# A change to a kernel

A Trainium2 kernel in raw Bass. Each change is traced through the code before it is run; then its result is given, and at the end why.

## The inputs

From the reference program:

~~~python
D_MODEL = 1024
BATCH = 1
SEQ = 256
DEPTH = 2
N_HEADS = 8
HEAD_DIM = 64
ATTN_WIDTH = 512
ROPE_DIM = 16
ROPE_THETA = 500000.0
IDX_HEADS = 8
IDX_DIM = 32
IDX_ROPE_DIM = 8
TOPK_MAX = 256
Q_BLOCK = 128
POOL_GROUPS = 4
POOL_GROUP_DIM = 128
POOL_WIDTH = 512
POOL_WINDOWS = (2, 4, 8, 16)
D_FF = 2816
N_EXPERTS = 8
TOP_K_EXPERTS = 2
D_FF_EXPERT = 3584
N_DENSE = (DEPTH + 1) // 2
N_MOE = DEPTH // 2
EPS = 1e-6
IN_SPLIT_SIZES = (ATTN_WIDTH, ATTN_WIDTH, ATTN_WIDTH, IDX_HEADS * IDX_DIM, IDX_DIM, IDX_HEADS, POOL_WIDTH, D_MODEL, D_MODEL)
IN_WIDTH = 4392
kernel_name = 'hybrid_dsa_pool_moe_block'
_drawn_inputs = setup_inputs
def setup_inputs(seed: int = 0) -> dict:
    key = jax.random.key(seed)
    ks = jax.random.split(key, 20)
    def nrm(k, shape, scale):
        return jax.random.normal(k, shape, jnp.float32) * scale
    return {
        'x': nrm(ks[0], (BATCH, SEQ, D_MODEL), 1.0),
        'mix_norm': 1.0 + nrm(ks[1], (DEPTH, D_MODEL), 0.02),
        'w_in': nrm(ks[2], (DEPTH, D_MODEL, IN_WIDTH), D_MODEL ** -0.5),
        'q_norm': 1.0 + nrm(ks[3], (DEPTH, HEAD_DIM), 0.02),
        'k_norm': 1.0 + nrm(ks[4], (DEPTH, HEAD_DIM), 0.02),
        'w_pool': nrm(ks[5], (DEPTH, POOL_GROUPS, POOL_GROUP_DIM, POOL_GROUP_DIM), POOL_GROUP_DIM ** -0.5),
        'pool_scale': 1.0 + nrm(ks[6], (DEPTH, POOL_WIDTH), 0.1),
        'w_attn_proj': nrm(ks[7], (DEPTH, ATTN_WIDTH, D_MODEL), ATTN_WIDTH ** -0.5),
        'w_pool_proj': nrm(ks[8], (DEPTH, POOL_WIDTH, D_MODEL), POOL_WIDTH ** -0.5),
        'w_out': nrm(ks[9], (DEPTH, D_MODEL, D_MODEL), D_MODEL ** -0.5),
        'ffn_norm': 1.0 + nrm(ks[10], (DEPTH, D_MODEL), 0.02),
        'dense_w1': nrm(ks[11], (N_DENSE, D_MODEL, D_FF), D_MODEL ** -0.5),
        'dense_w3': nrm(ks[12], (N_DENSE, D_MODEL, D_FF), D_MODEL ** -0.5),
        'dense_w2': nrm(ks[13], (N_DENSE, D_FF, D_MODEL), D_FF ** -0.5),
        'moe_router': nrm(ks[14], (N_MOE, D_MODEL, N_EXPERTS), D_MODEL ** -0.5),
        'moe_w1': nrm(ks[15], (N_MOE, N_EXPERTS, D_MODEL, D_FF_EXPERT), D_MODEL ** -0.5),
        'moe_w3': nrm(ks[16], (N_MOE, N_EXPERTS, D_MODEL, D_FF_EXPERT), D_MODEL ** -0.5),
        'moe_w2': nrm(ks[17], (N_MOE, N_EXPERTS, D_FF_EXPERT, D_MODEL), D_FF_EXPERT ** -0.5),
    }
def setup_inputs(seed=0):
    import zlib
    import numpy as np
    out = dict(_drawn_inputs(seed))
    spreads = {}
    factors = {'q_norm': 4.132, 'k_norm': 2.883}
    for name, (base, spread) in spreads.items():
        noise = np.random.default_rng([zlib.crc32(name.encode()), seed]).standard_normal(out[name].shape)
        drawn = base * np.exp(spread * noise) if base else spread * noise
        out[name] = __import__('jax').numpy.asarray(drawn.astype(out[name].dtype))
    for name, factor in factors.items():
        out[name] = (out[name] * factor).astype(out[name].dtype)
    return out
~~~

## The kernel

This version passes the check below. Parts that the changes do not touch are left out, as marked.

~~~python
from contextlib import ExitStack
import numpy as np
import concourse.bass as bass
from concourse import mybir
F32 = mybir.dt.float32
FR = mybir.dt.float32r
I32 = mybir.dt.int32
U32 = mybir.dt.uint32
ALU = mybir.AluOpType
ACT = mybir.ActivationFunctionType
AX = mybir.AxisListType
P = 128
D = 1024
S = 256
TT = S // P
KC = D // P
HEADS, HD, ROT = 8, 64, 16
AW = HEADS * HD
IH, IDIM, IROT = 8, 32, 8
IDXW = IH * IDIM + IDIM + IH
TOPK = 64
GROUPS = 4
WINDOWS = (2, 4, 8, 16)
FF = 2816
E = 8
FFE = 3584
EPS = 1e-6
NEG = -1e38
MARK = -3e38
MASKED = -1e30
THETA = 500000.0
SLOTS = 4
LOOK = SLOTS
LEAD = 2
FULL = 2048
HALF = 1024
NB_D = FF // 256
NB_E = FFE // 256
KC_D = FF // P
KC_E = FFE // P
ZCOL = [0, 512, 1024, 1832, 2344, 2856, 3368, 3880]
ZQ, ZK, ZV, ZU, ZGA, ZGP = 0, 1, 2, 3, 4, 6
MIX_CHUNKS = 2 + 2 * len(ZCOL) + 4 + 4
DENSE0 = MIX_CHUNKS
LAYER1 = DENSE0 + 2 * NB_D + KC_D
MOE0 = LAYER1 + MIX_CHUNKS
JOB_CHUNKS = 2 * NB_E + KC_E
NJ = 12
C_ID, C_TRI, C_NEG, C_IOTA, C_ONE = 0, 128, 256, 384, 512
C_COS, C_SIN, C_COSI, C_SINI = 640, 656, 672, 680
C_END = 688
def chunk_words(c):
    m = c - (LAYER1 if c >= LAYER1 else 0)
    if m < 2:
        return (KC // 2) * IDXW
    if DENSE0 + 2 * NB_D <= c < LAYER1:
        return HALF
    return FULL
def build(nc, A, out):
    with ExitStack() as ctx:
        def sb(name, shape, dt=F32, where=ctx):
            return where.enter_context(nc.sbuf_tensor(name, shape, dt))
        def sem(name):
            return ctx.enter_context(nc.semaphore(name))
# ... lines 65 to 67 left out
        X = sb("x_residual", [P, TT, D])
# ... lines 69 to 89 left out
        PT = sb("probsT", [P, 2, HEADS, P], F32, mixer)
# ... lines 91 to 93 left out
        L = sb("logits", [P, HEADS, S], F32, att)
# ... lines 95 to 114 left out
        moe = ExitStack()
# ... lines 116 to 121 left out
        yhi, ylo = hThi[:, :, P:S], hTlo[:, :, P:S]
# ... lines 123 to 126 left out
        selT = sb("selectT", [P, S], FR, moe)
# ... lines 128 to 138 left out
        gate = sb("gate", [P, TT, E], F32, moe)
        pm = sb("slot_of_token", [P, TT, E], F32, moe)
        ov = sb("overflow", [P, 4, E], F32, moe)
        tmp8 = sb("routing_tmp", [P, TT, E], F32, moe)
        posj = sb("slot_by_job", [P, TT, NJ], F32, moe)
        gatej = sb("gate_by_job", [P, TT, NJ], F32, moe)
        tabf = sb("job_table_f", [P, 16], F32, moe)
        tabi = sb("job_table", [P, 16], I32, moe)
        moe.close()
        bank = [ctx.enter_context(nc.psum_tensor(f"bank{i}", [P, 512], F32)) for i in range(8)]
        s_x = sem("x_loaded")
# ... lines 150 to 202 left out
        s_flo = sem("ffn_hiddenT_lo")
# ... lines 204 to 212 left out
        s_sel = sem("select_ready")
        s_g = sem("gather_done")
        s_ghi = sem("gather_hi")
        s_glo = sem("gather_lo")
        s_st = sem("selectT_done")
        s_sts = sem("selectT_in_sbuf")
        m_si = sem("moe_silu_done")
        m_hm = sem("moe_hidden_done")
        m_ft = sem("moe_hiddenT_done")
        m_fhi = sem("moe_hiddenT_hi")
        m_flo = sem("moe_hiddenT_lo")
        m_yhi = sem("moe_y_hi")
        m_ylo = sem("moe_y_lo")
        m_sc = sem("moe_scatter_done")
        m_xa = sem("moe_x_added")
        s_dve = sem("dve_step")
        s_act = sem("act_step")
# ... lines 230 to 232 left out
        def _(sp):
            def load(c, parts, dyn=0):
                if not (isinstance(dyn, int) and c < SLOTS):
                    sp.wait_ge(s_lo, dyn * SLOTS + (c - SLOTS + 1))
                for dst, src in parts:
                    sp.dma_start(dst, src).then_inc(s_ld[c % SLOTS], 16)
            def k_halves(c, w, rows, col, width):
                t = raw[:, c % SLOTS, 0:4 * width].rearrange("p (k n) -> p k n", n=width)
                v = w[rows:rows + 512, col:col + width].rearrange("(k p) n -> p k n", p=P)
                return [(t[:, 0:2], v[:, 0:2]), (t[:, 2:4], v[:, 2:4])]
            def up_pair(c, w1, w3, half, col):
                t = raw[:, c % SLOTS, :].rearrange("p (k n) -> p k n", n=512)
                rows = slice(half * 512, half * 512 + 512)
                return [(t[:, :, 256 * j:256 * j + 256],
                         w[rows, col].rearrange("(k p) n -> p k n", p=P)) for j, w in enumerate((w1, w3))]
            def down_row(c, w2, row):
                t = raw[:, c % SLOTS, 0:HALF]
                return [(t[:, 512 * j:512 * j + 512], w2[row, 512 * j:512 * j + 512]) for j in range(2)]
            def mixer_loads(l, c):
# ... lines 252 to 263 left out
                for nh in range(2):
                    for h in range(2):
                        load(c, k_halves(c, A["w_out"][l], 512 * h, 512 * nh, 512))
                        c += 1
            sp.dma_start(X[:], A["x"][0].rearrange("(t p) d -> p t d", p=P)).then_inc(s_x, 16)
            sp.dma_start(cst[:], A["consts"]).then_inc(s_cst, 16)
            for name, r, n in (("mix_norm", 0, 16), ("ffn_norm", 16, 16), ("pool_scale", 32, 8)):
                sp.dma_start(prow[r:r + n, :], A[name].rearrange("l (k p) -> (l k) p", p=P)).then_inc(s_par, 16)
            for j, name in enumerate(("q_norm", "k_norm")):
                v = nrow[:].rearrange("o (l j d) -> o l j d", l=2, j=2)
                for l in range(2):
                    sp.dma_start(v[:, l, j], A[name][l:l + 1, :]).then_inc(s_par, 16)
            for l in range(2):
                base = l * LAYER1
# ... lines 278 to 287 left out
            def up_chunk(m, e, g):
                t = raw8[m % 8].rearrange("p (k n) -> p k n", n=512)
                for j, w in enumerate((w1, w3)):
                    src = w[bass.ds(e * D + (m % 2) * 512, 512), bass.ds(g * 512 + (m % 4 // 2) * 256, 256)]
                    sp.dma_start(t[:, :, 256 * j:256 * j + 256],
                                 src.rearrange("(k p) n -> p k n", p=P)).then_inc(s_ld[m % 8], 16)
            def down_chunk(m, e, g):
                for j in range(2):
                    sp.dma_start(raw8[m % 8][:, 512 * j:512 * j + 512],
                                 w2[bass.ds(e * FFE + g * 512 + (m % 4) * P, P), 512 * j:512 * j + 512]
                                 ).then_inc(s_ld[m % 8], 16)
            def group(load_chunk, i, e, first, g, more=0):
                for k in range(4):
                    sp.wait_ge(s_lo, i * JOB_CHUNKS + more + (MOE0 + first + k - 8 + 1))
                    load_chunk(first + k, e, g)
            def job_loads(i, e):
                with sp.Fori(0, 2) as it:
                    for u in range(2):
                        group(up_chunk, i, e, 8 + 4 * u, it * 2 + (2 + u), it * 8)
                group(up_chunk, i, e, 24, 6)
                group(down_chunk, i, e, 28, 0)
                with sp.Fori(0, 3) as it:
                    for u in range(2):
                        group(down_chunk, i, e, 32 + 4 * u, it * 2 + (1 + u), it * 8)
            def next_job(i, e):
                for g in range(2):
                    group(up_chunk, i, e, JOB_CHUNKS + 4 * g, g)
            for m in range(8):
                if m < 4:
                    sp.wait_ge(s_lo, MOE0 + m - SLOTS + 1)
                elif m == 4:
                    sp.wait_ge(s_xd, 3)
                elif m == 7:
                    sp.wait_ge(s_xrl, 2)
                up_chunk(m, 0, m // 4)
            with sp.Fori(0, E - 1) as i:
                job_loads(i, i)
                next_job(i, i + 1)
            sp.wait_ge(s_tab, 1)
            njobs = sp.value_load(tabi[0:1, 15:16], min_val=E, max_val=NJ - 1)
            with sp.Fori(E - 1, njobs) as i:
# ... lines 329 to 333 left out
            for k in range(SLOTS):
                sp.wait_ge(s_lo, njobs * JOB_CHUNKS + (MOE0 + k - 8 + 1))
                for j in range(2):
                    sp.dma_start(raw8[k][:, 128 * j:128 * j + 128], A["moe_w2"][0, 0, 0:P, 0:P]).then_inc(s_ld[k], 16)
            sp.wait_ge(m_xa, njobs * 4 + LEAD)
            sp.dma_start(out[0].rearrange("(t p) d -> p t d", p=P), X[:]).then_inc(s_out, 16)
            sp.wait_ge(s_out, 16)
        @block.gpsimd
        def _(pool):
            for l in range(2):
                if l:
                    pool.wait_ge(s_xd, 2)
                pool.dma_start(band[:], A["pool_band"]).then_inc(s_pool[0], 16)
                pool.dma_start(wpool[:], A["w_pool"][l].rearrange("g c d -> c g d")).then_inc(s_pool[1], 16)
            pool.wait_ge(s_xd, 3)
            pool.dma_start(wr[:], A["moe_router"][0].rearrange("(k p) e -> p k e", p=P)).then_inc(s_wrl, 16)
        @block.scalar
        def _(act):
            steps = [0]
            def chain(ins):
                steps[0] += 1
                ins.then_inc(s_act, 1)
                act.wait_ge(s_act, steps[0])
            def split(c, n, dyn=0):
                act.wait_ge(s_ld[c % SLOTS], dyn * 32 + 32 * (c // SLOTS + 1))
                if not (isinstance(dyn, int) and c < SLOTS):
                    act.wait_ge(s_use, dyn * SLOTS + (c - SLOTS + 1))
                act.activation(whi[:, c % SLOTS, 0:n], raw[:, c % SLOTS, 0:n], ACT.Copy).then_inc(s_hi, 1)
            def split_m(m, n, dyn):
                act.wait_ge(s_ld[m % 8], dyn * 32 + 32 * (m // 8 + 1 + (MOE0 // SLOTS if m % 8 < 4 else 0)))
                act.wait_ge(s_use, dyn * 8 + (MOE0 + m - SLOTS + 1))
                act.activation(whi[:, m % SLOTS, 0:n], raw8[m % 8][:, 0:n], ACT.Copy).then_inc(s_hi, 1)
            def ahead(c):
                split(c + LOOK, chunk_words(c + LOOK) if c + LOOK < MOE0 else FULL)
            def hT_hi(te, scale0):
                for j in range(4):
                    act.wait_ge(s_tr, 4 * te + j + 1)
                    if scale0 is None:
                        act.activation(hThi[:, 2 * j:2 * j + 2, :], bank[j][:].rearrange("p (k t) -> p k t", t=S),
                                       ACT.Copy).then_inc(s_thi, 1)
                        continue
                    for q in range(2):
                        k = 2 * j + q
                        ins = act.activation(hThi[:, k, :], bank[j][:, q * S:q * S + S], ACT.Copy,
                                             scale=pcol[:, scale0 + k:scale0 + k + 1])
                    ins.then_inc(s_thi, 1)
            def norm(k):
                if k:
                    act.wait_ge(s_xd, k)
                else:
                    act.wait_ge(s_x, 16)
                for t in range(TT):
                    act.activation(xs[:, t, :], X[:, t, :], ACT.Square, accum_out=st[:, 0, t:t + 1]).then_inc(s_sq, 1)
                act.wait_ge(s_ms, k + 1)
                act.activation(st[:, 2, :], st[:, 1, :], ACT.Sqrt).then_inc(s_rms, 1)
# ... lines 389 to 467 left out
            layer(0, 0)
            def silu_d(b, q):
                act.wait_ge(s_use, b * 2 + (DENSE0 + 2))
                for t in range(TT):
                    ins = act.activation(hsD[:, q, t, :], bank[4 + 2 * q + t][:, 0:256], ACT.Silu)
                ins.then_inc(s_si, 1)
            def hid_hi_d(b, q):
                act.wait_ge(s_ft, b + 1)
                act.activation(hidDhi[:, bass.ds(b * 2, 2), :] if not isinstance(b, int) else hidDhi[:, 2 * b:2 * b + 2, :],
                               bank[q][:].rearrange("p (k t) -> p k t", t=S), ACT.Copy).then_inc(s_fhi, 1)
            for b in (0,):
                ahead(DENSE0)
                ahead(DENSE0 + 1)
                silu_d(0, 0)
            with act.Fori(0, 4) as it:
                for u in range(2):
                    c = DENSE0 + 2 + 2 * u
                    split(c + LOOK, FULL, it)
                    hid_hi_d(it * 2 + u, u)
                    split(c + 1 + LOOK, FULL, it)
                    silu_d(it * 2 + (1 + u), 1 - u)
            for b in range(9, NB_D):
                ahead(DENSE0 + 2 * b)
                hid_hi_d(b - 1, (b - 1) % 2)
                ahead(DENSE0 + 2 * b + 1)
                silu_d(b, b % 2)
            hid_hi_d(NB_D - 1, (NB_D - 1) % 2)
            c = DENSE0 + 2 * NB_D
            with act.Fori(0, 4) as it:
                for k in range(SLOTS):
# ... lines 498 to 509 left out
            def gathered_hi(i):
                for j in range(2):
                    act.wait_ge(s_g, i * 2 + (j + 1))
                    for q in range(4):
                        k = 4 * j + q
                        ins = act.activation(hehi[:, k, :], bank[2 + j][:, q * P:q * P + P], ACT.Copy,
                                             scale=pcol[:, 24 + k:25 + k])
                    ins.then_inc(s_ghi, 1)
# ... lines 518 to 520 left out
            with act.Fori(0, njobs) as i:
                j8 = i * (JOB_CHUNKS // 8)
                def silu_m(b, q):
                    act.wait_ge(s_use, i * JOB_CHUNKS + b * 2 + (MOE0 + 2))
                    act.activation(hsM[:, q, :], bank[4 + q][:, 0:256], ACT.Silu).then_inc(m_si, 1)
                def hid_hi_m(b, q):
                    act.wait_ge(m_ft, i * NB_E + b + 1)
                    dst = hidMhi[:, 2 * b:2 * b + 2, :] if isinstance(b, int) else hidMhi[:, bass.ds(b * 2, 2), :]
                    act.activation(dst, bank[q][:, 0:256].rearrange("p (k t) -> p k t", t=P),
                                   ACT.Copy).then_inc(m_fhi, 1)
                def pair(p, n, more=0, dyn=0, first=False):
                    for u in range(2):
                        m = 4 * p + 2 * u + LOOK
                        b = more * 2 + (2 * p + u)
                        split_m(m, n, j8 + dyn)
                        if first and u == 0:
                            act.wait_ge(s_st, i + 1)
                            act.activation(selT[:], bank[1][:, 0:S], ACT.Copy).then_inc(s_sts, 1)
                        else:
                            hid_hi_m(b - 1, 1 - u)
                        split_m(m + 1, n, j8 + dyn)
                        silu_m(b, u)
                pair(0, FULL, first=True)
                with act.Fori(0, 2) as it:
                    pair(1, FULL, it * 2, it)
# ... lines 546 to 566 left out
        def _(pe):
            def three(dst, ahi, alo, bhi, blo, start, stop):
                pe.matmul(dst, ahi, bhi, start=start, stop=False)
                pe.matmul(dst, ahi, blo, start=False, stop=False)
                return pe.matmul(dst, alo, bhi, start=False, stop=stop)
            def weights(c, n, width):
                s = c % SLOTS
                return [t[:, s, 0:n * width].rearrange("p (k n) -> p k n", n=width) for t in (whi, wlo)]
            def chunk(c, dst, ahi, alo, k0, width, start, stop, dyn=0, tiles=TT, n=4):
                pe.wait_ge(s_lo, dyn * SLOTS + c + 1)
                bhi, blo = weights(c, n, width)
                for t in range(tiles):
                    for k in range(n):
                        a = [x[:, k0 + k, t * P:(t + 1) * P] for x in (ahi, alo)]
                        ins = three(dst[t], *a, bhi[:, k, :], blo[:, k, :], start and k == 0, stop and k == n - 1)
                ins.then_inc(s_use, 1)
                return ins
            def transposes_hT(te, src):
                for j in range(4):
                    for q in range(2):
                        for t in range(TT):
                            ins = pe.transpose(bank[j][:, q * S + t * P:q * S + t * P + P], src(2 * j + q, t), ident)
                    ins.then_inc(s_tr, 1)
            def norm_T(k, te):
                pe.wait_ge(s_xs, TT * (k + 1))
                transposes_hT(te, lambda kc, t: xs[:, t, kc * P:kc * P + P])
# ... lines 593 to 708 left out
            def hiddenT_d(b, q):
                pe.wait_ge(s_hm, b + 1)
                for f in range(2):
                    for t in range(TT):
                        ins = pe.transpose(bank[q][:, f * S + t * P:f * S + t * P + P],
                                           hsD[:, q, t, f * P:f * P + P], ident)
                ins.then_inc(s_ft, 1)
            def block_d(b, q, c, dyn, prev=True, prev2=True):
                dst = [bank[4 + 2 * q + t][:] for t in range(TT)]
                chunk(c, dst, hThi, hTlo, 0, 512, True, False, dyn)
                if prev:
                    if prev2:
                        pe.wait_ge(s_flo, b - 2 + LEAD)
                    hiddenT_d(b - 1, 1 - q)
                chunk(c + 1, dst, hThi, hTlo, 4, 512, False, True, dyn)
# ... lines 724 to 728 left out
            for k in range(KC_D):
                c = DENSE0 + 2 * NB_D + k
                pe.wait_ge(s_flo, k // 2 + 1 + LEAD)
                pe.wait_ge(s_lo, c + 1)
                if k == 0:
# ... lines 734 to 752 left out
            pe.matmul(bank[5][:, 2 * E:3 * E], ones, tmp8[:, 0, :], start=True, stop=False)
            pe.matmul(bank[5][:, 2 * E:3 * E], ones, tmp8[:, 1, :], start=False, stop=True).then_inc(s_pos, 1)
            def gather(i):
                pe.wait_ge(s_sel, i + 1)
                for j in range(2):
                    for q in range(4):
                        k = 4 * j + q
                        for t in range(TT):
                            for x in (xrhi, xrlo):
                                ins = pe.matmul(bank[2 + j][:, q * P:q * P + P], x[:, t, k * P:k * P + P],
                                                selR[:, t, :], start=(t == 0 and x is xrhi),
                                                stop=(t == TT - 1 and x is xrlo))
                    ins.then_inc(s_g, 1)
            pe.wait_ge(s_xrl, 2)
            gather(0)
            pe.wait_ge(s_tab, 1)
            njobs = pe.value_load(tabi[0:1, 15:16], min_val=E, max_val=NJ - 1)
            with pe.Fori(0, njobs) as i:
                jd = JOB_CHUNKS // SLOTS
                def hiddenT_m(b, q):
                    pe.wait_ge(m_hm, i * NB_E + b + 1)
                    for f in range(2):
                        ins = pe.transpose(bank[q][:, f * P:f * P + P], hsM[:, q, f * P:f * P + P], ident)
                    ins.then_inc(m_ft, 1)
                def pair(it, first=False):
                    for u in range(2):
                        c = MOE0 + 2 * u
                        b = it * 2 + u
                        if not first:
                            pe.wait_ge(m_hm, i * NB_E + b - 1)
                        chunk(c, [bank[4 + u][:]], hehi, helo, 0, 512, True, False, i * jd + it, tiles=1)
                        if first and u == 0:
                            pe.wait_ge(m_xa, i * 4 + LEAD)
                            for t in range(TT):
                                ins = pe.matmul(bank[1][:, t * P:t * P + P], selR[:, t, :], identR[:],
                                                start=True, stop=True)
                            ins.then_inc(s_st, 1)
                        else:
                            if not first:
                                pe.wait_ge(m_flo, i * NB_E + b - 2 + LEAD)
                            hiddenT_m(b - 1, 1 - u)
                        chunk(c + 1, [bank[4 + u][:]], hehi, helo, 4, 512, False, True, i * jd + it, tiles=1)
                pe.wait_ge(s_glo, i * 2 + 2)
                pair(0, first=True)
                with pe.Fori(1, NB_E // 2) as it:
                    pair(it)
                pe.wait_ge(s_sel, i + 2)
                gather(i + 1)
                for k in range(KC_E):
                    c = MOE0 + 2 * NB_E + k
                    if k == 4:
                        hiddenT_m(NB_E - 1, (NB_E - 1) % 2)
                    if k == 0:
                        pe.wait_ge(m_flo, i * NB_E + NB_E - 1 + LEAD)
                    if k == KC_E - 2:
                        pe.wait_ge(m_flo, i * NB_E + NB_E + LEAD)
                    pe.wait_ge(s_lo, i * JOB_CHUNKS + c + 1)
                    for nh in range(2):
                        w = [x[:, c % SLOTS, 512 * nh:512 * nh + 512] for x in (whi, wlo)]
                        ins = three(bank[6 + nh][:], hidMhi[:, k, :], hidMlo[:, k, :], *w, k == 0, k == KC_E - 1)
                    ins.then_inc(s_use, 1)
                pe.wait_ge(m_ylo, i * 2 + 2)
                pe.wait_ge(s_sts, i + 1)
                pe.wait_ge(s_glo, i * 2 + 4)
                for t in range(TT):
                    for nh in range(2):
                        for y in (yhi, ylo):
                            ins = pe.matmul(bank[2 * t + nh][:], selT[:, t * P:t * P + P],
                                            y[:, 4 * nh:4 * nh + 4, :], start=(y is yhi), stop=(y is ylo))
                        ins.then_inc(m_sc, 1)
        @block.vector
        def _(dve):
            steps = [0]
            def chain(ins):
                steps[0] += 1
                ins.then_inc(s_dve, 1)
                dve.wait_ge(s_dve, steps[0])
            def split(c, n, dyn=0):
                dve.wait_ge(s_hi, dyn * SLOTS + c + 1)
                s = c % SLOTS
                dve.tensor_tensor(wlo[:, s, 0:n], raw[:, s, 0:n], whi[:, s, 0:n], ALU.subtract).then_inc(s_lo, 1)
            def split_m(m, n, dyn):
                dve.wait_ge(s_hi, dyn * 8 + (MOE0 + m + 1))
                dve.tensor_tensor(wlo[:, m % SLOTS, 0:n], raw8[m % 8][:, 0:n], whi[:, m % SLOTS, 0:n],
                                  ALU.subtract).then_inc(s_lo, 1)
            def ahead(c):
                split(c + LOOK, chunk_words(c + LOOK) if c + LOOK < MOE0 else FULL)
            def hT_lo(te, scale0):
                for j in range(4):
                    dve.wait_ge(s_thi, 4 * te + j + 1)
                    if scale0 is None:
                        dve.tensor_tensor(hTlo[:, 2 * j:2 * j + 2, :], bank[j][:].rearrange("p (k t) -> p k t", t=S),
                                          hThi[:, 2 * j:2 * j + 2, :], ALU.subtract).then_inc(s_tlo, 1)
                        continue
                    for q in range(2):
                        k = 2 * j + q
                        ins = dve.scalar_tensor_tensor(hTlo[:, k, :], bank[j][:, q * S:q * S + S],
                                                       pcol[:, scale0 + k:scale0 + k + 1], hThi[:, k, :],
                                                       ALU.mult, ALU.subtract)
                    ins.then_inc(s_tlo, 1)
            def rsqrt(r, rms, ms, t):
                chain(dve.reciprocal(r, rms))
                chain(dve.tensor_tensor(t, r, r, ALU.mult))
                chain(dve.tensor_tensor(t, t, ms, ALU.mult))
                chain(dve.tensor_scalar(t, t, -0.5, 1.5, ALU.mult, ALU.add))
                chain(dve.tensor_tensor(r, r, t, ALU.mult))
            def norm(k):
                dve.wait_ge(s_sq, TT * (k + 1))
                dve.tensor_scalar(st[:, 1, :], st[:, 0, :], 1.0 / D, EPS, ALU.mult, ALU.add).then_inc(s_ms, 1)
                dve.wait_ge(s_rms, k + 1)
                dve.wait_ge(s_ms, k + 1)
                rsqrt(st[:, 3, :], st[:, 2, :], st[:, 1, :], st[:, 0, :])
                for t in range(TT):
                    dve.tensor_scalar(xs[:, t, :], X[:, t, :], st[:, 3, t:t + 1], None, ALU.mult).then_inc(s_xs, 1)
            def rope(v, half, cos, sin, tmp):
                x1, x2 = v[:, :, :, 0:half], v[:, :, :, half:2 * half]
                dve.tensor_tensor(tmp[0], x1, cos, ALU.mult)
                dve.tensor_tensor(tmp[1], x2, sin, ALU.mult)
                dve.tensor_tensor(tmp[2], x2, cos, ALU.mult)
                chain(dve.tensor_tensor(tmp[3], x1, sin, ALU.mult))
                dve.tensor_tensor(x1, tmp[0], tmp[1], ALU.subtract)
                return dve.tensor_tensor(x2, tmp[2], tmp[3], ALU.add)
            def table(off, half, heads):
                v = cst[:, off:off + TT * half].rearrange("p (t o d) -> p t o d", t=TT, o=1)
                return v.broadcast_to([P, TT, heads, half])
            def layer(l, c0):
# ... lines 879 to 895 left out
                def tmps(heads, half):
                    n = TT * heads * half
                    return [flat[:, i * n:i * n + n].rearrange("p (t h d) -> p t h d", t=TT, h=heads) for i in range(4)]
# ... lines 899 to 987 left out
                for nh in range(2):
# ... lines 989 to 996 left out
                    chain(ins)
                    dve.tensor_tensor(ga, ga, gp, ALU.add).then_inc(s_m, 1)
                hT_lo(3 * l + 1, None)
                for nh in range(2):
# ... lines 1001 to 1007 left out
                ins.then_inc(s_xd, 1)
                norm(2 * l + 1)
                hT_lo(3 * l + 2, 16 + 8 * l)
            for s in (s_flo, m_flo, m_xa):
                dve.nop().then_inc(s, LEAD)
            dve.wait_ge(s_prt, 1)
            dve.tensor_copy(pcol[:], bank[6][:, 0:40]).then_inc(s_pcol, 1)
# ... lines 1015 to 1017 left out
            layer(0, 0)
            def mul_d(b, q):
                dve.wait_ge(s_si, b + 1)
                for t in range(TT):
                    ins = dve.tensor_tensor(hsD[:, q, t, :], hsD[:, q, t, :], bank[4 + 2 * q + t][:, 256:512], ALU.mult)
                ins.then_inc(s_hm, 1)
            def hid_lo_d(b, q):
                dve.wait_ge(s_fhi, b + 1)
                hi, lo = (x[:, 2 * b:2 * b + 2, :] if isinstance(b, int) else x[:, bass.ds(b * 2, 2), :]
                          for x in (hidDhi, hidDlo))
                dve.tensor_tensor(lo, bank[q][:].rearrange("p (k t) -> p k t", t=S), hi, ALU.subtract).then_inc(s_flo, 1)
            ahead(DENSE0)
            ahead(DENSE0 + 1)
            mul_d(0, 0)
            with dve.Fori(0, 4) as it:
                for u in range(2):
                    c = DENSE0 + 2 + 2 * u
                    split(c + LOOK, FULL, it)
                    hid_lo_d(it * 2 + u, u)
                    split(c + 1 + LOOK, FULL, it)
                    mul_d(it * 2 + (1 + u), 1 - u)
            for b in range(9, NB_D):
                ahead(DENSE0 + 2 * b)
                hid_lo_d(b - 1, (b - 1) % 2)
                ahead(DENSE0 + 2 * b + 1)
                mul_d(b, b % 2)
            hid_lo_d(NB_D - 1, (NB_D - 1) % 2)
            c = DENSE0 + 2 * NB_D
            with dve.Fori(0, 4) as it:
                for k in range(SLOTS):
# ... lines 1048 to 1060 left out
            dve.wait_ge(s_wrh, 1)
            dve.tensor_tensor(wrlo[:], wr[:], wrhi[:], ALU.subtract).then_inc(s_wrh, 1)
            dve.wait_ge(s_rt, 1)
            chain(dve.tensor_copy(lg[:].rearrange("p t e -> p (t e)"), bank[4][:, 0:TT * E]))
            for t in range(TT):
                chain(dve.max(v8[:, t, :], lg[:, t, :]))
            for t in range(TT):
# ... lines 1068 to 1085 left out
            pos = bank[5][:, 0:2 * E].rearrange("p (t e) -> p t e", t=TT)
            chain(dve.scalar_tensor_tensor(pm[:], pos, 1.0, tmp8[:], ALU.add, ALU.mult))
            chain(dve.tensor_scalar(pm[:], pm[:], -1.0, None, ALU.add))
            dve.tensor_copy(posj[:, :, 0:E], pm[:])
            chain(dve.tensor_copy(gatej[:, :, 0:E], gate[:]))
            def select(i):
                for t in range(TT):
                    col = posj[:, t, i:i + 1] if isinstance(i, int) else posj[:, t, bass.ds(i, 1)]
                    ins = dve.tensor_scalar(selR[:, t, :], cst[:, C_IOTA:C_IOTA + P], col, None, ALU.is_equal)
                ins.then_inc(s_sel, 1)
            select(0)
            over, cum, rank, one8 = (ov[:, i, :] for i in range(4))
# ... lines 1098 to 1104 left out
            for q in range(NJ - E):
                chain(dve.tensor_scalar(one8, rank, float(q + 1), None, ALU.is_equal))
                pick = ov[:, 3:4, :].broadcast_to([P, TT, E])
                chain(dve.tensor_tensor(tmp8[:], pm[:], pick, ALU.mult))
                chain(dve.tensor_reduce(pr[:, 0, :], tmp8[:], AX.X, ALU.add))
                dve.tensor_scalar(posj[:, :, E + q], pr[:, 0, :], -float(P), None, ALU.add)
                chain(dve.tensor_tensor(tmp8[:], gate[:], pick, ALU.mult))
                chain(dve.tensor_reduce(gatej[:, :, E + q], tmp8[:], AX.X, ALU.add))
                chain(dve.tensor_tensor(tmp8[:, 0, :], iota8, one8, ALU.mult))
                chain(dve.tensor_reduce(tabf[:, E + q:E + q + 1], tmp8[:, 0, :], AX.X, ALU.add))
            dve.tensor_copy(tabi[:], tabf[:]).then_inc(s_tab, 1)
            def gathered_lo(i):
                for j in range(2):
                    dve.wait_ge(s_ghi, i * 2 + (j + 1))
                    for q in range(4):
                        k = 4 * j + q
                        ins = dve.scalar_tensor_tensor(helo[:, k, :], bank[2 + j][:, q * P:q * P + P],
                                                       pcol[:, 24 + k:25 + k], hehi[:, k, :], ALU.mult, ALU.subtract)
                    ins.then_inc(s_glo, 1)
            gathered_lo(0)
            dve.wait_ge(s_tab, 1)
            njobs = dve.value_load(tabi[0:1, 15:16], min_val=E, max_val=NJ - 1)
            with dve.Fori(0, njobs) as i:
                j8 = i * (JOB_CHUNKS // 8)
                def mul_m(b, q):
                    dve.wait_ge(m_si, i * NB_E + b + 1)
                    dve.tensor_tensor(hsM[:, q, :], hsM[:, q, :], bank[4 + q][:, 256:512], ALU.mult).then_inc(m_hm, 1)
                def hid_lo_m(b, q):
                    dve.wait_ge(m_fhi, i * NB_E + b + 1)
                    hi, lo = (x[:, 2 * b:2 * b + 2, :] if isinstance(b, int) else x[:, bass.ds(b * 2, 2), :]
                              for x in (hidMhi, hidMlo))
                    dve.tensor_tensor(lo, bank[q][:, 0:256].rearrange("p (k t) -> p k t", t=P), hi,
                                      ALU.subtract).then_inc(m_flo, 1)
                def pair(p, n, more=0, dyn=0, first=False):
                    for u in range(2):
                        m = 4 * p + 2 * u + LOOK
                        b = more * 2 + (2 * p + u)
                        split_m(m, n, j8 + dyn)
                        if first and u == 0:
                            dve.wait_ge(s_st, i + 1)
                            select(i + 1)
                        else:
                            hid_lo_m(b - 1, 1 - u)
                        split_m(m + 1, n, j8 + dyn)
                        mul_m(b, u)
                pair(0, FULL, first=True)
                with dve.Fori(0, 2) as it:
                    pair(1, FULL, it * 2, it)
# ... lines 1153 to 1167 left out
                for j in range(2):
                    dve.wait_ge(m_yhi, i * 2 + j + 1)
                    dve.tensor_tensor(ylo[:, 4 * j:4 * j + 4, :], bank[6 + j][:].rearrange("p (k n) -> p k n", n=P),
                                      yhi[:, 4 * j:4 * j + 4, :], ALU.subtract).then_inc(m_ylo, 1)
                split_m(d0 + 27, FULL, j8)
                for t in range(TT):
                    for nh in range(2):
                        dve.wait_ge(m_sc, i * 4 + 2 * t + nh + 1)
                        v = X[:, t, 512 * nh:512 * nh + 512]
                        dve.scalar_tensor_tensor(v, bank[2 * t + nh][:], gatej[:, t, bass.ds(i, 1)], v,
                                                 ALU.mult, ALU.add).then_inc(m_xa, 1)
def shape_constants():
    c = np.zeros((P, C_END), np.float32)
    i = np.arange(P)
    c[:, C_ID:C_ID + P] = np.eye(P)
    c[:, C_TRI:C_TRI + P] = i[:, None] < i[None, :]
    c[:, C_NEG:C_NEG + P] = np.where(i[None, :] <= i[:, None], 0.0, NEG)
    c[:, C_IOTA:C_IOTA + P] = i[None, :]
    c[:, C_ONE:C_ONE + P] = 1.0
    pos = np.arange(S, dtype=np.float32)
    for rot, co, so in ((ROT, C_COS, C_SIN), (IROT, C_COSI, C_SINI)):
        inv = np.power(np.float32(THETA), -np.arange(0, rot, 2, dtype=np.float32) / np.float32(rot))
        ang = (pos[:, None] * inv[None, :]).astype(np.float32)
        for f, o in ((np.cos, co), (np.sin, so)):
            t = f(ang.astype(np.float64)).astype(np.float32).reshape(TT, P, rot // 2)
            c[:, o:o + TT * rot // 2] = t.transpose(1, 0, 2).reshape(P, -1)
    band = np.zeros((GROUPS, S, S))
    for g, w in enumerate(WINDOWS):
        for t in range(S):
            band[g, max(0, t - w + 1):t + 1, t] = 1.0 / min(t + 1, w)
            band[g, t, t] -= 1.0
    b = np.concatenate([band[:, 0:P, :], band[:, P:, P:]], axis=2).transpose(1, 0, 2)
    return c, np.ascontiguousarray(b.astype(np.float32))
_INS = ["x", "mix_norm", "w_in", "q_norm", "k_norm", "w_pool", "pool_scale", "w_attn_proj", "w_pool_proj", "w_out",
        "ffn_norm", "dense_w1", "dense_w3", "dense_w2", "moe_router", "moe_w1", "moe_w3", "moe_w2"]
def kernel(**inputs):
    import concourse.bacc as _bacc
    from concourse.bass_utils import run_bass_kernel_spmd as _run
    nc = _bacc.Bacc("TRN2", target_bir_lowering=False, num_devices=1)
    arrays = {f"in_{n}": np.ascontiguousarray(inputs[n]) for n in _INS}
    arrays["in_consts"], arrays["in_pool_band"] = shape_constants()
    A = {n[3:]: nc.dram_tensor(n, a.shape, mybir.dt.from_np(a.dtype), kind="ExternalInput").ap()
         for n, a in arrays.items()}
    o = nc.dram_tensor("out_0", (1, S, D), F32, kind="ExternalOutput").ap()
    build(nc, A, o)
    r = _run(nc, [arrays], core_ids=[0])
    return r.results[0]["out_0"]
~~~

## The check

Each version is built for the chip and then run in the instruction-level simulator with its race detector on. The run must end, and the outputs must be finite and agree with the reference within bounds. A version can fail by a data race, a semaphore race, a deadlock, NaN or inf, wrong values, a read of memory that it has not written, or a refusal by the build. The simulator fills memory that was never written with NaN and refuses most reads of bytes that still belong to an earlier tile.

## Change 1, to the kernel above

~~~diff
--- before.py
+++ after.py
@@ -141,7 +141,7 @@
         ov = sb("overflow", [P, 4, E], F32, moe)
         tmp8 = sb("routing_tmp", [P, TT, E], F32, moe)
         posj = sb("slot_by_job", [P, TT, NJ], F32, moe)
-        gatej = sb("gate_by_job", [P, TT, NJ], F32, moe)
+        gatej = sb("gate_by_job", [P, TT, NJ + 1], F32, moe)
         tabf = sb("job_table_f", [P, 16], F32, moe)
         tabi = sb("job_table", [P, 16], I32, moe)
         moe.close()
@@ -221,6 +221,7 @@
         m_ft = sem("moe_hiddenT_done")
         m_fhi = sem("moe_hiddenT_hi")
         m_flo = sem("moe_hiddenT_lo")
+        s_y0 = sem("moe_y_cleared")
         m_yhi = sem("moe_y_hi")
         m_ylo = sem("moe_y_lo")
         m_sc = sem("moe_scatter_done")
@@ -335,7 +336,7 @@
                 sp.wait_ge(s_lo, njobs * JOB_CHUNKS + (MOE0 + k - 8 + 1))
                 for j in range(2):
                     sp.dma_start(raw8[k][:, 128 * j:128 * j + 128], A["moe_w2"][0, 0, 0:P, 0:P]).then_inc(s_ld[k], 16)
-            sp.wait_ge(m_xa, njobs * 4 + LEAD)
+            sp.wait_ge(m_xa, njobs * 4 + 4)
             sp.dma_start(out[0].rearrange("(t p) d -> p t d", p=P), X[:]).then_inc(s_out, 16)
             sp.wait_ge(s_out, 16)
         @block.gpsimd
@@ -475,22 +476,21 @@
                 act.wait_ge(s_ft, b + 1)
                 act.activation(hidDhi[:, bass.ds(b * 2, 2), :] if not isinstance(b, int) else hidDhi[:, 2 * b:2 * b + 2, :],
                                bank[q][:].rearrange("p (k t) -> p k t", t=S), ACT.Copy).then_inc(s_fhi, 1)
-            for b in (0,):
-                ahead(DENSE0)
-                ahead(DENSE0 + 1)
-                silu_d(0, 0)
+            ahead(DENSE0)
+            silu_d(0, 0)
+            ahead(DENSE0 + 1)
             with act.Fori(0, 4) as it:
                 for u in range(2):
                     c = DENSE0 + 2 + 2 * u
                     split(c + LOOK, FULL, it)
                     hid_hi_d(it * 2 + u, u)
+                    silu_d(it * 2 + (1 + u), 1 - u)
                     split(c + 1 + LOOK, FULL, it)
-                    silu_d(it * 2 + (1 + u), 1 - u)
             for b in range(9, NB_D):
                 ahead(DENSE0 + 2 * b)
                 hid_hi_d(b - 1, (b - 1) % 2)
+                silu_d(b, b % 2)
                 ahead(DENSE0 + 2 * b + 1)
-                silu_d(b, b % 2)
             hid_hi_d(NB_D - 1, (NB_D - 1) % 2)
             c = DENSE0 + 2 * NB_D
             with act.Fori(0, 4) as it:
@@ -533,13 +533,13 @@
                         m = 4 * p + 2 * u + LOOK
                         b = more * 2 + (2 * p + u)
                         split_m(m, n, j8 + dyn)
-                        if first and u == 0:
+                        if not (first and u == 0):
+                            hid_hi_m(b - 1, 1 - u)
+                        if first and u == 1:
                             act.wait_ge(s_st, i + 1)
                             act.activation(selT[:], bank[1][:, 0:S], ACT.Copy).then_inc(s_sts, 1)
-                        else:
-                            hid_hi_m(b - 1, 1 - u)
+                        silu_m(b, u)
                         split_m(m + 1, n, j8 + dyn)
-                        silu_m(b, u)
                 pair(0, FULL, first=True)
                 with act.Fori(0, 2) as it:
                     pair(1, FULL, it * 2, it)
@@ -763,7 +763,16 @@
                                                 selR[:, t, :], start=(t == 0 and x is xrhi),
                                                 stop=(t == TT - 1 and x is xrlo))
                     ins.then_inc(s_g, 1)
+            def scatter(i):
+                pe.wait_ge(m_ylo, i * 2 + LEAD)
+                for t in range(TT):
+                    for nh in range(2):
+                        for y in (yhi, ylo):
+                            ins = pe.matmul(bank[4 * t + 2 + nh][:], selT[:, t * P:t * P + P],
+                                            y[:, 4 * nh:4 * nh + 4, :], start=(y is yhi), stop=(y is ylo))
+                        ins.then_inc(m_sc, 1)
             pe.wait_ge(s_xrl, 2)
+            pe.wait_ge(s_y0, 1)
             gather(0)
             pe.wait_ge(s_tab, 1)
             njobs = pe.value_load(tabi[0:1, 15:16], min_val=E, max_val=NJ - 1)
@@ -781,22 +790,23 @@
                         if not first:
                             pe.wait_ge(m_hm, i * NB_E + b - 1)
                         chunk(c, [bank[4 + u][:]], hehi, helo, 0, 512, True, False, i * jd + it, tiles=1)
-                        if first and u == 0:
-                            pe.wait_ge(m_xa, i * 4 + LEAD)
+                        if not (first and u == 0):
+                            if not first:
+                                pe.wait_ge(m_flo, i * NB_E + b - 2 + LEAD)
+                            hiddenT_m(b - 1, 1 - u)
+                        if first and u == 1:
                             for t in range(TT):
                                 ins = pe.matmul(bank[1][:, t * P:t * P + P], selR[:, t, :], identR[:],
                                                 start=True, stop=True)
                             ins.then_inc(s_st, 1)
-                        else:
-                            if not first:
-                                pe.wait_ge(m_flo, i * NB_E + b - 2 + LEAD)
-                            hiddenT_m(b - 1, 1 - u)
                         chunk(c + 1, [bank[4 + u][:]], hehi, helo, 4, 512, False, True, i * jd + it, tiles=1)
+                        if first and u == 0:
+                            scatter(i)
                 pe.wait_ge(s_glo, i * 2 + 2)
                 pair(0, first=True)
                 with pe.Fori(1, NB_E // 2) as it:
                     pair(it)
-                pe.wait_ge(s_sel, i + 2)
+                pe.wait_ge(m_xa, i * 4 + 4)
                 gather(i + 1)
                 for k in range(KC_E):
                     c = MOE0 + 2 * NB_E + k
@@ -804,6 +814,7 @@
                         hiddenT_m(NB_E - 1, (NB_E - 1) % 2)
                     if k == 0:
                         pe.wait_ge(m_flo, i * NB_E + NB_E - 1 + LEAD)
+                        pe.wait_ge(m_xa, i * 4 + 4)
                     if k == KC_E - 2:
                         pe.wait_ge(m_flo, i * NB_E + NB_E + LEAD)
                     pe.wait_ge(s_lo, i * JOB_CHUNKS + c + 1)
@@ -811,15 +822,7 @@
                         w = [x[:, c % SLOTS, 512 * nh:512 * nh + 512] for x in (whi, wlo)]
                         ins = three(bank[6 + nh][:], hidMhi[:, k, :], hidMlo[:, k, :], *w, k == 0, k == KC_E - 1)
                     ins.then_inc(s_use, 1)
-                pe.wait_ge(m_ylo, i * 2 + 2)
-                pe.wait_ge(s_sts, i + 1)
-                pe.wait_ge(s_glo, i * 2 + 4)
-                for t in range(TT):
-                    for nh in range(2):
-                        for y in (yhi, ylo):
-                            ins = pe.matmul(bank[2 * t + nh][:], selT[:, t * P:t * P + P],
-                                            y[:, 4 * nh:4 * nh + 4, :], start=(y is yhi), stop=(y is ylo))
-                        ins.then_inc(m_sc, 1)
+            scatter(njobs)
         @block.vector
         def _(dve):
             steps = [0]
@@ -1008,7 +1011,7 @@
                 ins.then_inc(s_xd, 1)
                 norm(2 * l + 1)
                 hT_lo(3 * l + 2, 16 + 8 * l)
-            for s in (s_flo, m_flo, m_xa):
+            for s in (s_flo, m_flo, m_ylo):
                 dve.nop().then_inc(s, LEAD)
             dve.wait_ge(s_prt, 1)
             dve.tensor_copy(pcol[:], bank[6][:, 0:40]).then_inc(s_pcol, 1)
@@ -1027,20 +1030,20 @@
                           for x in (hidDhi, hidDlo))
                 dve.tensor_tensor(lo, bank[q][:].rearrange("p (k t) -> p k t", t=S), hi, ALU.subtract).then_inc(s_flo, 1)
             ahead(DENSE0)
+            mul_d(0, 0)
             ahead(DENSE0 + 1)
-            mul_d(0, 0)
             with dve.Fori(0, 4) as it:
                 for u in range(2):
                     c = DENSE0 + 2 + 2 * u
                     split(c + LOOK, FULL, it)
                     hid_lo_d(it * 2 + u, u)
+                    mul_d(it * 2 + (1 + u), 1 - u)
                     split(c + 1 + LOOK, FULL, it)
-                    mul_d(it * 2 + (1 + u), 1 - u)
             for b in range(9, NB_D):
                 ahead(DENSE0 + 2 * b)
                 hid_lo_d(b - 1, (b - 1) % 2)
+                mul_d(b, b % 2)
                 ahead(DENSE0 + 2 * b + 1)
-                mul_d(b, b % 2)
             hid_lo_d(NB_D - 1, (NB_D - 1) % 2)
             c = DENSE0 + 2 * NB_D
             with dve.Fori(0, 4) as it:
@@ -1061,6 +1064,9 @@
             dve.wait_ge(s_wrh, 1)
             dve.tensor_tensor(wrlo[:], wr[:], wrhi[:], ALU.subtract).then_inc(s_wrh, 1)
             dve.wait_ge(s_rt, 1)
+            for z in (yhi, ylo, selT[:]):
+                ins = dve.memset(z, 0.0)
+            ins.then_inc(s_y0, 1)
             chain(dve.tensor_copy(lg[:].rearrange("p t e -> p (t e)"), bank[4][:, 0:TT * E]))
             for t in range(TT):
                 chain(dve.max(v8[:, t, :], lg[:, t, :]))
@@ -1087,7 +1093,8 @@
             chain(dve.scalar_tensor_tensor(pm[:], pos, 1.0, tmp8[:], ALU.add, ALU.mult))
             chain(dve.tensor_scalar(pm[:], pm[:], -1.0, None, ALU.add))
             dve.tensor_copy(posj[:, :, 0:E], pm[:])
-            chain(dve.tensor_copy(gatej[:, :, 0:E], gate[:]))
+            dve.memset(gatej[:, :, 0:1], 0.0)
+            chain(dve.tensor_copy(gatej[:, :, 1:E + 1], gate[:]))
             def select(i):
                 for t in range(TT):
                     col = posj[:, t, i:i + 1] if isinstance(i, int) else posj[:, t, bass.ds(i, 1)]
@@ -1109,7 +1116,7 @@
                 chain(dve.tensor_reduce(pr[:, 0, :], tmp8[:], AX.X, ALU.add))
                 dve.tensor_scalar(posj[:, :, E + q], pr[:, 0, :], -float(P), None, ALU.add)
                 chain(dve.tensor_tensor(tmp8[:], gate[:], pick, ALU.mult))
-                chain(dve.tensor_reduce(gatej[:, :, E + q], tmp8[:], AX.X, ALU.add))
+                chain(dve.tensor_reduce(gatej[:, :, E + q + 1], tmp8[:], AX.X, ALU.add))
                 chain(dve.tensor_tensor(tmp8[:, 0, :], iota8, one8, ALU.mult))
                 chain(dve.tensor_reduce(tabf[:, E + q:E + q + 1], tmp8[:, 0, :], AX.X, ALU.add))
             dve.tensor_copy(tabi[:], tabf[:]).then_inc(s_tab, 1)
@@ -1121,6 +1128,13 @@
                         ins = dve.scalar_tensor_tensor(helo[:, k, :], bank[2 + j][:, q * P:q * P + P],
                                                        pcol[:, 24 + k:25 + k], hehi[:, k, :], ALU.mult, ALU.subtract)
                     ins.then_inc(s_glo, 1)
+            def add_rows(i):
+                for t in range(TT):
+                    for nh in range(2):
+                        dve.wait_ge(m_sc, i * 4 + 2 * t + nh + 1)
+                        v = X[:, t, 512 * nh:512 * nh + 512]
+                        dve.scalar_tensor_tensor(v, bank[4 * t + 2 + nh][:], gatej[:, t, bass.ds(i, 1)], v,
+                                                 ALU.mult, ALU.add).then_inc(m_xa, 1)
             gathered_lo(0)
             dve.wait_ge(s_tab, 1)
             njobs = dve.value_load(tabi[0:1, 15:16], min_val=E, max_val=NJ - 1)
@@ -1139,14 +1153,16 @@
                     for u in range(2):
                         m = 4 * p + 2 * u + LOOK
                         b = more * 2 + (2 * p + u)
+                        if first and u == 1:
+                            add_rows(i)
                         split_m(m, n, j8 + dyn)
-                        if first and u == 0:
+                        if not (first and u == 0):
+                            hid_lo_m(b - 1, 1 - u)
+                        if first and u == 1:
                             dve.wait_ge(s_st, i + 1)
                             select(i + 1)
-                        else:
-                            hid_lo_m(b - 1, 1 - u)
+                        mul_m(b, u)
                         split_m(m + 1, n, j8 + dyn)
-                        mul_m(b, u)
                 pair(0, FULL, first=True)
                 with dve.Fori(0, 2) as it:
                     pair(1, FULL, it * 2, it)
@@ -1170,12 +1186,7 @@
                     dve.tensor_tensor(ylo[:, 4 * j:4 * j + 4, :], bank[6 + j][:].rearrange("p (k n) -> p k n", n=P),
                                       yhi[:, 4 * j:4 * j + 4, :], ALU.subtract).then_inc(m_ylo, 1)
                 split_m(d0 + 27, FULL, j8)
-                for t in range(TT):
-                    for nh in range(2):
-                        dve.wait_ge(m_sc, i * 4 + 2 * t + nh + 1)
-                        v = X[:, t, 512 * nh:512 * nh + 512]
-                        dve.scalar_tensor_tensor(v, bank[2 * t + nh][:], gatej[:, t, bass.ds(i, 1)], v,
-                                                 ALU.mult, ALU.add).then_inc(m_xa, 1)
+            add_rows(njobs)
 def shape_constants():
     c = np.zeros((P, C_END), np.float32)
     i = np.arange(P)
~~~

### Trace

1. The diff in order.
 - `gatej` grows to NJ+1 = 13 columns. `s_y0` is new. SP's `m_xa` wait becomes `njobs * 4 + 4`.
 - Dense loop, ACT and DVE: `silu_d`/`mul_d` move ahead of the second split.
 - MoE `pair` on ACT: the `selT` copy moves to u==1 and `silu_m` precedes the second split.
 - PE: `scatter(i)` on banks `4*t+2+nh` (2, 3, 6, 7), called after u==0 and after the loop. The `selR` transposes move to u==1, and waits are exchanged.
 - DVE: LEAD goes to `m_ylo` instead of `m_xa`. It memsets `yhi`, `ylo`, `selT`; shifts `gatej` by one; and moves `add_rows` to u==1 and after the loop.

2. `gatej` contents. Column 0 is set by `dve.memset(gatej[:, :, 0:1], 0.0)`, columns 1..8 by the copy of `gate`, and `E + q + 1` for q = 0..3 gives 9..12. Thus all 13 are written, and column i holds the gate of job i-1. The largest index is njobs ≤ 11. The growth is 8 bytes per partition.

3. Dense order. Could `silu_d(0)` block a split that PE needs? It waits for `s_use` of DENSE0+2, so for chunk DENSE0+1, which was split two or more chunks earlier because LOOK = 4. PE's block 1 needs chunks DENSE0+2 and DENSE0+3, also already split, plus `s_hm` 1 from `mul_d(0)`. In a middle trip, `silu_d(b)` needs chunk 2b+1, split during block b-2. No cycle forms. For banks, block 2 rewrites 4 and 5 after `hiddenT_d(0)` waited on `s_hm` 1, which is incremented after both silu and mul read them.

4. Job 0, start. `scatter(0)` reads `yhi`, `ylo`, `selT`. DVE memsets all three and increments `s_y0` on the last. PE waits `s_y0` 1 before `gather(0)`. The Trainium skill's PSUM page calls the VectorE queue strict FIFO, so the increment of the last covers the other two. `m_ylo` starts at LEAD = 2, so the wait `0*2 + 2` is met. The sums are 0, times gate 0: X is unchanged and finite.

5. Do those memsets hit live bytes? `yhi` and `ylo` are columns P:S of `hThi`/`hTlo`, read by the router matmuls. The memsets come after `dve.wait_ge(s_rt, 1)`, the wait before the logits are read from bank 4. `selT` lies in the reused `moe` region; its neighbours there are set in lines left out, as is the exact place of the `xs` reads behind `s_xrl`. No printed line shows an overlap. The memset of a float32r view is the one new operand form; PSUM is not touched, and the Trainium skill does not say it is refused.

6. Job loop, deadlock question. At u==0 PE runs chunk 0, chunk 1, then `scatter(i)`, which needs only `m_ylo` from job i-1. ACT: split 4 (use of chunk 0), silu 0 (chunk 1), split 5. DVE: split 4, mul 0, split 5, then `add_rows(i)`, waiting for `m_sc` up to 4i+4. PE reaches that without anything further from DVE. At u==1 PE uses chunk 2, `hiddenT_m(0,0)` (`m_hm` 1, from mul 0), the transposes with `s_st`, and chunk 3, already split by lookahead. ACT then does split 6, hid_hi 0, `selT`, silu 1. DVE does split 6, hid_lo 0, `select(i + 1)`, mul 1. All proceed.

7. `selT` lifetime. `scatter(i)` must read job i-1's `selT`. The overwrite on ACT waits `s_st` i+1, raised by a PE matmul issued after `scatter(i)`; the TensorE page states that matmuls complete in program order, so the old value is safe. The wait `s_sts` was removed: is the new value ready for `scatter(i+1)`? It waits `m_ylo` 2(i+1)+2, raised by DVE after `m_yhi`, which ACT raises after the `selT` copy in its FIFO. That chain covers the missing wait.

8. Bank 1. The `selR` transposes write it at u==1; the next writer is `hiddenT_m(1, 1)` at b = 2. Its `m_flo` wait of 14i+2 does not name the `selT` read. But it waits `m_hm` 14i+2, from mul 1, which waits silu 1, which ACT issues after the `selT` copy. Ordered. Before the transposes, bank 1 held hidden block 13, whose readers the wait at `KC_E - 2` drained.

9. Banks 2 and 3. `scatter(i)` follows `s_glo` 2i+2, so the gather is evacuated. `gather(i+1)` follows `m_xa` 4i+4, so all four adds have read. With LEAD removed from `m_xa`, that count is exact: `add_rows(0..i)` gives 4(i+1). The removed `s_sel` wait remains inside `gather` as `pe.wait_ge(s_sel, i + 1)`, here i+2.

10. The tail: `scatter(njobs)` has no `s_glo` wait, although bank 2 holds `gather(njobs)`. Does its evacuation precede? `gathered_lo(i + 1)` must sit in the loop lines left out before the `ylo` subtraction, since the printed lines after it hold only `split_m(d0+27)`. Then DVE order puts it before `m_ylo`, and each `gathered_lo` step waits `s_ghi`, covering ACT's read. The exact line is unseen, but the printed surroundings leave no other place within the job loop.

11. Banks 6 and 7. They are read for job i-1's `yhi` and `ylo`; `m_ylo` 2i+2 comes after both. Down-projection matmuls follow the `m_xa` wait at k == 0. For job 0, DVE's dense-layer readers precede `s_y0` in DVE order; ACT's dense-layer reads in `silu_d` precede `mul_d` through `s_si`, and its other readers, if any, are in lines left out.

12. `yhi`/`ylo` overwrite. The new values derive from banks 6 and 7 after the down matmuls, which PE issues after `scatter(i)`, so its reads are over. `selR` is rewritten after `s_st` i+1 and read by `gather(i+1)` under its own `s_sel` wait.

13. End. `add_rows(njobs)` brings `m_xa` to 4*njobs+4, exactly SP's wait before the store, so the store follows every add. `m_sc` totals 4*njobs+4, matching its waits.

14. Weighing. The riskiest new access is the tail scatter into bank 2 without `s_glo`, closed by `m_ylo` through DVE order. Next is the early memset of `selT` and the float32r views; `s_rt` and `s_y0` order these as far as is printed. No failure follows from a printed line, so the forecast is a pass, with some doubt for unseen aliasing and the memset's dtype.

Verdict before the run: it passes the check (chance of passing: 79 in 100).

### Result

The version was refused by the build.

~~~text
AssertionError: memset: ap has dtype dt.float32r, which MEMSET cannot write (the compiler back end fails NEFF generation with NCC_IXCG864, an ISA check); memset a float32 bitcast of the access pattern instead, ap.bitcast(dt.float32), which fills it with the constant's float32 bits (a float32r matmul truncates the low 12 mantissa bits of whatever the tile holds)
  line 1223, in kernel: build(nc, A, o)
  line 826, in build: @block.vector
  line 1068, in _: ins = dve.memset(z, 0.0)
~~~

## Trying a fix

The message refuses a memset whose operand has dtype float32r; its line 1068 is `ins = dve.memset(z, 0.0)`, which change 1 added. The loop passes `yhi`, `ylo` and `selT[:]`. `selT` is declared with `FR`, and `yhi` and `ylo` are slices of `hThi` and `hTlo`, whose declarations are left out and are likely `FR` too. Steps 5 and 14 noticed the operand form but let it stand. The zeros are needed, because `scatter(0)` reads all three before any job has filled them. A repair has to write the same bytes through a float32 view. The bitcast in the loop body covers all three operands and keeps the matmuls' float32r views; zero has no low mantissa bits to lose. The other new memset writes `gatej`, declared `F32`, and needs no change.

~~~diff
--- before.py
+++ after.py
@@ -1066,5 +1066,5 @@
             dve.wait_ge(s_rt, 1)
             for z in (yhi, ylo, selT[:]):
-                ins = dve.memset(z, 0.0)
+                ins = dve.memset(z.bitcast(F32), 0.0)
             ins.then_inc(s_y0, 1)
             chain(dve.tensor_copy(lg[:].rearrange("p t e -> p (t e)"), bank[4][:, 0:TT * E]))
~~~

The memset now sees float32 for each operand, as the message asks, over the same addresses, and `s_y0` still follows the last one. No count or space total changes. What remains is what the refusal hid: `selT` may share bytes with a tensor still read when `s_rt` arrives, and the new tail scatter relies on a left-out evacuation. The printed order of `m_sc`, `m_xa` and `m_ylo` holds, so a pass is the likelier end. Chance of passing: 85 in 100.

The patched version passed the check.

The run confirms that the bitcast cures the fault: the build accepts the version and the check passes, though the patched version was not run on a chip. It gives up nothing of the change. The dtype of `hThi` and `hTlo` was guessed from left-out lines. "The zeros are needed" is too strong: column 0 of `gatej` is 0.0, so finite values would leave `X` unchanged. "A repair has to write the same bytes through a float32 view" is also too strong: the refusal names MEMSET, and the kernel already writes `selT` in its float32r form with an ACT activation.

## Why change 1 failed

The deciding rule comes from the builder's own assertion, raised as the instruction is created in `build`: MEMSET cannot write an access pattern of dtype float32r. `selT` alone, declared with `FR`, is enough to break it. Before the change no printed line put a memset on these buffers; the printed writer of `selT` is an ACT activation with `ACT.Copy`.

On a chip. The build refuses this version, so no program exists and nothing reaches a chip.

The trace in hindsight. Step 5 went wrong. It saw the operand, "The memset of a float32r view is the one new operand form", and let it stand because it had found no refusal, which is not evidence that the form is legal. Step 14 left only some doubt for the dtype. The printed code gave a warning: `selT` is declared `FR`, while the other memset of the change, on `gatej`, has an `F32` target. The exact rule stands in the message, so knowing the builder's rule was needed to be certain.

Step 4 also treated the three memsets as valid instructions and reasoned only about their order and the zeros they leave. Step 6 holds: PE needs nothing further from DVE before `m_sc`, because lookahead had already made the splits of chunks 0 and 1. The run of the patched version does not contradict the ordering steps.

To carry over. When a change adds a memset, read the declared dtype of every target: a float32r access pattern is refused by the build, while a float32 bitcast of it is accepted and writes the constant's bits.
